# A change to a kernel

A Trainium2 kernel in Tile. Each change is traced through the code before it is run; then its result is given, and at the end why.

## The inputs

From the reference program:

~~~python
D_MODEL = 1024
BATCH = 1
SEQ = 2048
DEPTH = 1
HEAD_DIM = 64
A_Q_HEADS = 8
A_KV_HEADS = 2
A_WINDOW = 128
B_GROUPS = ((128, 1), (512, 4), (2048, 16))
B_HEADS_PER_GROUP = 8
A_WIDTH = A_Q_HEADS * HEAD_DIM
B_WIDTH = B_HEADS_PER_GROUP * HEAD_DIM
N_BRANCHES = 2
N_BUCKETS = 32
MAX_DISTANCE = 1024
REL_HEADS = A_Q_HEADS + len(B_GROUPS) * B_HEADS_PER_GROUP
PROJ_SIZES = (A_WIDTH, A_KV_HEADS * HEAD_DIM, A_KV_HEADS * HEAD_DIM,
              len(B_GROUPS) * B_WIDTH, len(B_GROUPS) * B_WIDTH, len(B_GROUPS) * B_WIDTH,
              A_WIDTH, B_WIDTH, N_BRANCHES * D_MODEL)
IN_WIDTH = sum(PROJ_SIZES)
EPS = 1e-6
NEG_INF = -1e30
kernel_name = "hybrid_gated_window_dilated_attention_block"
_drawn_inputs = setup_inputs
def setup_inputs(seed: int = 0) -> dict:
    key = jax.random.key(seed)
    ks = jax.random.split(key, 16)
    f32 = jnp.float32
    x = jax.random.normal(ks[0], (BATCH, SEQ, D_MODEL), f32)
    norm_gain = 1.0 + 0.02 * jax.random.normal(ks[1], (DEPTH, D_MODEL), f32)
    w_in = jax.random.normal(ks[2], (DEPTH, D_MODEL, IN_WIDTH), f32) * D_MODEL ** -0.5
    q_norm_a = 1.0 + 0.02 * jax.random.normal(ks[3], (DEPTH, HEAD_DIM), f32)
    k_norm_a = 1.0 + 0.02 * jax.random.normal(ks[4], (DEPTH, HEAD_DIM), f32)
    q_norm_b = 1.0 + 0.02 * jax.random.normal(ks[5], (DEPTH, HEAD_DIM), f32)
    k_norm_b = 1.0 + 0.02 * jax.random.normal(ks[6], (DEPTH, HEAD_DIM), f32)
    sink_a = 0.5 * jax.random.normal(ks[7], (DEPTH, A_Q_HEADS), f32)
    rel_bias = 0.5 * jax.random.normal(ks[8], (N_BUCKETS, REL_HEADS), f32)
    w_branch_a = jax.random.normal(ks[9], (DEPTH, A_WIDTH, D_MODEL), f32) * A_WIDTH ** -0.5
    w_branch_b = jax.random.normal(ks[10], (DEPTH, B_WIDTH, D_MODEL), f32) * B_WIDTH ** -0.5
    b_merge = 0.1 * jax.random.normal(ks[11], (DEPTH, N_BRANCHES, D_MODEL), f32)
    w_out = jax.random.normal(ks[12], (DEPTH, D_MODEL, D_MODEL), f32) * D_MODEL ** -0.5
    return {"x": x, "norm_gain": norm_gain, "w_in": w_in, "q_norm_a": q_norm_a,
            "k_norm_a": k_norm_a, "q_norm_b": q_norm_b, "k_norm_b": k_norm_b,
            "sink_a": sink_a, "rel_bias": rel_bias, "w_branch_a": w_branch_a,
            "w_branch_b": w_branch_b, "b_merge": b_merge, "w_out": w_out}
def setup_inputs(seed=0):
    import zlib
    import numpy as np
    out = dict(_drawn_inputs(seed))
    spreads = {}
    factors = {'norm_gain': 8.0,
     'q_norm_a': 8.0,
     'k_norm_a': 8.0,
     'q_norm_b': 8.0,
     'k_norm_b': 8.0,
     'sink_a': 8.0,
     'rel_bias': 3.027,
     'b_merge': 8.0}
    for name, (base, spread) in spreads.items():
        noise = np.random.default_rng([zlib.crc32(name.encode()), seed]).standard_normal(out[name].shape)
        drawn = base * np.exp(spread * noise) if base else spread * noise
        out[name] = jnp.asarray(drawn.astype(out[name].dtype))
    for name, factor in factors.items():
        out[name] = (out[name] * factor).astype(out[name].dtype)
    return out
~~~

## The kernel

This version passes the check below. Parts that the changes do not touch are left out, as marked.

~~~python
from contextlib import ExitStack
import heapq
import numpy as np
import concourse.bass as bass
import concourse.tile as tile
from concourse import mybir
from concourse.masks import make_identity
F32 = mybir.dt.float32
F16 = mybir.dt.float16
I32 = mybir.dt.int32
AF = mybir.ActivationFunctionType
OP = mybir.AluOpType
# ... lines 13 to 15 left out
S = 2048
D = 1024
NT = S // 128
NCH = D // 128
# ... lines 20 to 26 left out
SE = S + 256
NG = 12
def unit_order():
    us = [("A", 0, 0)]
    for p in range(4):
        us.append(("B", p, 1))
        if p == 0:
            us.append(("A", 1, 0))
        us.append(("B", p, 2))
        us.append(("B", p, 0))
    return us
UNITS = unit_order()
NU = len(UNITS)
NPAIR = 8 * NU
EVAC = (0.015, 0.025, 0.11)
NORM = (0.028, 0.14, 0.324, 0.63, 0.748, 0.908, 0.972, 1.155, 1.24)
LS = 2.899
LAGS = {'A': (-0.03, 0, 0.017, 0.142, 0.274, 0.354, 0.434), 'B': (-0.156, -0.001, 0.06, 0.2, 0.32, 0.456, 0.556)}
LV = {'A': 1.065, 'B': 1.829}
OUT = 0.007
A_MERGE = (0.085, 0.224, 0.51, 0.59, 1.398, 0.699)
B_MERGE = (-0.037, 0.133, 0.333, 0.507, 0.665, 0.991)
Y_PART = (-0.02, 0.571, 0.797, 0.981, 1.031)
GATE = (-0.062, 0.084, 0.255)
W_STEP = (0.1, 0.6, 1.9, 0.445, 4.186, 0.117, 0.301)
W_MAX = (3.542, 3.596)
G_PREP = (5.907,)
# ... lines 54 to 62 stand in the diff
X_G = (7.5, 15.282, 45.87)
X_GP = (2.1, 5.694, 7.094, 7.694, 8.894, 10.194)
X_GS = 6.5
X_W = (14.0, 38.0, 48.0, 1.1, 4.8, 5.2, 6.3, 0.6, 50.255)
X_TH = (0.8, 2.173, 3.5)
XT_BUFS = 14
KQ_BUFS = 6
VT_BUFS = 10
PT_BUFS = 4
N_BIAS_A = 384
N_BIAS_B = 256
def block_kernel(tc, x, w_units, w_gate, w_mrg, w_out, w_bra, w_brk, gain, qkg, sink, bias_a, bias_b, b_merge, out):
    nc = tc.nc
    V = nc.vector
    A = nc.scalar
    G = nc.gpsimd
    T = nc.tensor
    es = ExitStack()
    cst = es.enter_context(tc.tile_pool(name="cst", bufs=1))
    xs = ExitStack()
    xp = xs.enter_context(tc.tile_pool(name="xp", bufs=1, side="right"))
    wps = ExitStack()
    wp = wps.enter_context(tc.tile_pool(name="wp", bufs=2, side="right"))
    sm = es.enter_context(tc.tile_pool(name="sm", bufs=4))
    us = es.enter_context(tc.tile_pool(name="us", bufs=1))
# ... lines 88 to 92 left out
    dr = es.enter_context(tc.tile_pool(name="dr", bufs=1, space=DRAM))
# ... lines 94 to 98 left out
    XH = xp.tile([128, NCH, SE], F16, name="XH")
    XL = xp.tile([128, NCH, SE], F16, name="XL")
# ... lines 101 to 117 left out
    def split_tiles(u):
        wfull[u] = [wp.tile([128, 3584], F16, name=f"w{k}") for k in "hl"]
        return [t[:, :3072].rearrange("p (a b) -> p a b", b=384) for t in wfull[u]]
    def w_load(u, parts=(0, 1, 2, 3)):
        if u not in wtiles:
            wtiles[u] = [raw_tile()]
        raw = wtiles[u][0]
        src, n = (w_units[u], 384) if u < NU else (w_mrg[u - NU], 256)
        for i in parts:
            nc.sync.dma_start(out=raw[:, 2 * i:2 * i + 2, :n], in_=src[:, 2 * i:2 * i + 2, :])
    held = [False, True]
# ... lines 129 to 131 left out
        held[0] = held[1]
# ... lines 133 to 136 left out
        held[0] = False
# ... lines 138 to 148 left out
    def w_square(u, i):
        raw = wtiles[u][0]
# ... lines 151 to 153 left out
        c = slice(2 * i, 2 * i + 2)
        A.activation(wtiles[u][2][:, c, :n], raw[:, c, :n], AF.Square, accum_out=wtiles[u][3][:, i:i + 1])
    def w_sum(u):
        ps = norm_sum(wtiles[u][3][:])
        if ps is None:
            return False
        wtiles[u][3] = ps
    def w_pow(u):
        raw, wh, wl, ps = wtiles[u]
        s, inv = norm_pow(ps)
        wtiles[u] = [raw, s, inv, wh, wl]
    def w_hi(u, i):
        n = 384 if u < NU else 256
        raw, s, inv, wh, wl = wtiles[u]
        c = slice(2 * i, 2 * i + 2)
        A.activation(wh[:, c, :n], raw[:, c, :n], AF.Copy, scale=s[:])
    def w_lo(u, i):
        n = 384 if u < NU else 256
        raw, s, inv, wh, wl = wtiles[u]
        c = slice(2 * i, 2 * i + 2)
        V.scalar_tensor_tensor(wl[:, c, :n], raw[:, c, :n], s[:], wh[:, c, :n], OP.mult, OP.subtract)
# ... lines 175 to 186 left out
    def rs_guess(a, n):
        y = sm.tile([128, 10], F32, name="rs_y")
        A.activation(y[:, :n], a, AF.Ln)
        A.activation(y[:, :n], y[:, :n], AF.Exp, scale=-0.5)
# ... lines 191 to 203 left out
    zd = [dr.tile([2, S, 132], F32, name=f"zd{p}") for p in range(4)]
    ytd = dr.tile([8, 128, S], F32, name="ytd")
    gtd = [dr.tile([128, S], F32, name=f"gtd{c}") for c in range(2)]
    mgd = dr.tile([2, 8, 128, S], F32, name="mgd")
    ymx = us.tile([128, 32], F32, name="ymx")
    ys, yi = {}, {}
    main = ExitStack()
    gps = ExitStack()
    gp = gps.enter_context(tc.tile_pool(name="gp", bufs=1, side="right"))
    pj_p = main.enter_context(tc.tile_pool(name="pj", bufs=2, space=PSUM))
    s_p = main.enter_context(tc.tile_pool(name="sp", bufs=3, space=PSUM))
    pt_p = main.enter_context(tc.tile_pool(name="pt", bufs=1, space=PSUM))
    norm_bank = [lambda: pt_p.tile([128, 512], F32, name="pt")]
    pv_p = main.enter_context(tc.tile_pool(name="pv", bufs=2, space=PSUM))
    order = ExitStack()
    order.enter_context(tc.manual_schedule())
    def tproj(ps, wh, wl, c0, q, nch=NCH, XHt=XH, XLt=XL, ch0=0):
        for f in tproj_list(ps, wh, wl, c0, q, nch, XHt, XLt, ch0):
            f()
    def tproj_list(ps, wh, wl, c0, q, nch=NCH, XHt=XH, XLt=XL, ch0=0):
        n = 3 * nch
        ts = slice(512 * q, 512 * q + 512)
        out = []
        for ch in range(ch0, ch0 + nch):
            for w, xx in ((wh, XHt), (wh, XLt), (wl, XHt)):
                i = len(out)
                out.append(lambda w=w, xx=xx, ch=ch, i=i: T.matmul(
# ... lines 231 to 233 left out
    def g_load(c, raw=None):
        if raw is None:
            raw = sp0.tile([128, NCH, 128], F32, name="graw", bufs=2)[:]
        nc.sync.dma_start(out=raw, in_=w_gate[c])
        gw[c] = [raw]
    def g_square(c):
        gh = sp0.tile([128, NCH, 128], F16, name="gh", bufs=2)
        gl = sp0.tile([128, NCH, 128], F16, name="gl", bufs=2)
# ... lines 242 to 244 left out
    def g_sum(c):
        ps = norm_sum(gw[c][3][:], 1)
        if ps is None:
            return False
        gw[c][3] = ps
    def g_pow(c):
        raw, gh, gl, ps = gw[c]
# ... lines 252 to 254 left out
        gw[c] = (gh, gl, ih, raw, s)
    def g_hi(c):
        gh, gl, ih, raw, s = gw[c]
        A.activation(gh[:], raw, AF.Copy, scale=s[:])
    def g_lo(c):
        gh, gl, ih, raw, s = gw[c]
        V.scalar_tensor_tensor(gl[:], raw, s[:], gh[:], OP.mult, OP.subtract)
# ... lines 262 to 267 left out
    def gate_steps(ps, c, q, ih, m):
        th = []
        def tanh():
            th.append(gp.tile([128, 512], F32, name="yo", bufs=3))
            if m is None:
                A.activation(th[0][:], ps[:], AF.Tanh, scale=ih[:])
            else:
                i = 8 * (m % 2) + m // 2
                A.activation(th[0][:], ps[:], AF.Tanh, bias=bmh[:, i:i + 1], scale=ih[:])
        def gate():
            if m is None:
# ... lines 279 to 281 left out
        def store():
            d = gtd[c][:] if m is None else mgd[m % 2, m // 2]
            nc.sync.dma_start(out=d[:, 512 * q:512 * q + 512], in_=th[0][:])
            done.add(("gt", c, q))
        return tanh, gate, store
    heap, seq = [], [0]
    def at(t, f, *args):
        seq[0] += 1
        heapq.heappush(heap, (t, seq[0], f, args))
    now = [0.0]
    def until(t):
        while heap and heap[0][0] <= t:
            now[0], _, f, args = heapq.heappop(heap)
            f(*args)
    def chain(steps):
        steps = sorted(steps, key=lambda e: e[0])
        done = [0]
        def go(k):
            if done[0] < k or steps[k][1](*steps[k][2:]) is False:
# ... lines 301 to 303 left out
        for k, e in enumerate(steps):
            at(e[0], go, k)
    st = ExitStack()
    sp0 = st.enter_context(tc.tile_pool(name="sp0", bufs=1))
# ... lines 308 to 311 left out
    GT, ISIG, NSIG = [], [], []
# ... lines 313 to 326 left out
    def x_square(t):
# ... lines 328 to 330 left out
        jk = sp0.tile([128, D], F16, name="jk")
# ... lines 332 to 338 left out
        xss[g] = sm.tile([128, 4], F32, name="xr")
# ... lines 340 to 346 left out
    def gain_scale():
# ... lines 348 to 351 left out
        gp2.append(ucol())
        gi2.append(ucol())
# ... lines 354 to 360 left out
    def x_hi(t, h):
        A.activation(XH[:, 4 * h:4 * h + 4, 128 * t:128 * t + 128], xps[t, h][:], AF.Copy)
    def x_lo(t, h):
        ts = slice(128 * t, 128 * t + 128)
        V.tensor_tensor(XL[:, 4 * h:4 * h + 4, ts], xps[t, h][:], XH[:, 4 * h:4 * h + 4, ts], OP.subtract)
        done.add(("x", t, h))
    def x_again(t, X):
        G.tensor_copy(X[:, :, S + 128 * t:S + 128 * t + 128], X[:, :, 128 * t:128 * t + 128])
    def head_gain(b):
# ... lines 370 to 379 left out
        GT.append(g)
        ISIG.append(isig)
        NSIG.append(nsig)
# ... lines 383 to 393 left out
    for t in range(NT):
# ... lines 395 to 406 left out
        if t < 2:
            for k in range(2):
                at(ready_time(t) + 1.0 + 1.2 * k, x_again, t, (XH, XL)[k])
# ... lines 410 to 423 left out
    def stream(pos, share, mm):
        for k, m in enumerate(mm):
            until(pos + share * k / len(mm))
            m()
        return pos + share
    pos = 0
    for q in range(4):
        ready = ready_time(4 * q + 3) + .1
        pos = max(pos, ready)
        until(pos)
        assert all(("x", t, h) in done for t in range(4 * q, 4 * q + 4) for h in range(2))
        for c in range(2):
            mm, after = g_step(c, q)
            pos = stream(pos, 5.2, mm)
            for k, f in enumerate(after):
                at(pos + X_TH[k], f)
    until(1e9)
    st.close()
    A.preload_act_table_set("natural_log_exp_and_others")
    wk = main.enter_context(tc.tile_pool(name="wk", bufs=2, reuse_waits="tile"))
    bp = main.enter_context(tc.tile_pool(name="bp", bufs=1, reuse_waits="tile"))
    def xclass(X, g, r):
        return X[:].rearrange("p c (j d) -> p c d j", d=DIL[g])[:, :, r, :]
    class Unit:
        def __init__(self, u):
# ... lines 449 to 455 left out
            else:
                self.nq, self.nk, self.nv = 2, 2, 2
                self.d = DIL[self.g]
                self.n = S // self.d // 128
# ... lines 460 to 474 left out
        def bias_load(self):
            big = self.u % 2 == 0
            b = bp.tile([128, 4, N_BIAS_A] if big else [128, 4, 128], F32, name=f"b{self.u % 2}")
# ... lines 478 to 485 left out
    def subset(X, g, r, c, aligned):
        o = 128 * c if aligned else (128 * c or S // DIL[g]) - 64
        return xclass((XH, XL)[X], g, r)[:, :, o:o + 128]
    class Pair:
# ... lines 490 to 493 left out
        def matmuls(self, i):
# ... lines 495 to 497 left out
            for a, b, aligned in ((0, 128, True), (128, 384, False)) if un.shift else ((0, 384, True),):
                h, lo = subset(0, un.g, r, c, aligned), subset(1, un.g, r, c, aligned)
                k = 0
                for ch in range(NCH):
                    for lhs, rhs in ((h, un.wh), (h, un.wl), (lo, un.wh)):
                        out.append(lambda lhs=lhs, rhs=rhs, ch=ch, a=a, b=b, k=k: T.matmul(
# ... lines 504 to 506 left out
        def plan(self, e):
# ... lines 508 to 510 left out
            steps = (self.square, self.stats, self.newton, self.scale, self.gain, self.hi, self.lo, self.swap, self.turn)
            for d, f in zip(NORM, steps):
                at(e[1] + d, f)
        def evac_qk(self, i):
# ... lines 515 to 517 left out
            A.activation(self.rw[:, n * i:n * i + n], self.ps[i][:, :n], AF.Copy)
        def v_hi(self, i):
# ... lines 520 to 523 left out
            if un.shift and self.subsets[i][1] == 0:
                vt = wk.tile([128, 2, 130], F16, name="vw", bufs=4)
            else:
                vt = wk.tile([128, 2, 130], F16, name="vt", bufs=VT_BUFS)
            G.memset(vt[:, :nv, HD:HD + 1], 2.0 ** -14)
            A.activation(vt[:, :nv, 0:HD], psv, AF.Copy, scale=VSC)
            self.vt[i] = vt, psv
        def v_lo(self, i):
            vt, psv = self.vt[i]
            nv = self.un.nv
            V.scalar_tensor_tensor(vt[:, :nv, 66:130], psv, VSC, vt[:, :nv, 0:HD], OP.mult, OP.subtract)
            self.un.v[self.subsets[i]] = vt
        def square(self):
            n = 2 * self.nh * HD
            self.sp = wk.tile([128, 2, 6, 2, HD], F16, name="spl")
# ... lines 539 to 550 left out
        def scale(self):
# ... lines 552 to 560 left out
        def hi(self):
            n = 2 * self.nh
            self.q = self.rw[:, :n * HD].rearrange("p (s h e) -> p s h e", s=2, e=HD)
            A.activation(self.sp[:, :, :self.nh, 0, :], self.q, AF.Copy)
        def lo(self):
            sp, nh = self.sp, self.nh
            V.tensor_tensor(sp[:, :, :nh, 1, :], self.q, sp[:, :, :nh, 0, :], OP.subtract)
# ... lines 568 to 571 left out
        def turn(self):
            for i, s in enumerate(self.subsets):
                if self.un.shift and s[1] == 0:
                    kq = wk.tile([128, 6, 128], F16, name="kq0", bufs=3)
                else:
                    kq = wk.tile([128, 6, 128], F16, name="kq", bufs=KQ_BUFS)
                nc.sync.dma_start_transpose(out=kq[:], in_=self.sp[:, i].rearrange("p a b c -> p (a b c)"))
                self.un.kq[s] = kq
    class Item:
        def __init__(self, un, r, i, h0):
# ... lines 582 to 584 left out
            if un.kind == "A":
                cs = [c for c in (i - 1, i, i + 1) if 0 <= c < n]
                self.keys = [((0, c), 0, 128) for c in cs]
                self.b0 = 128 * (cs[0] - i + 1)
            elif n == 1:
                cs = [0]
                self.keys = [((r, 0), 0, 128)]
                self.b0 = 64
            else:
                cs = [i, (i + 1) % n]
                self.keys = [((r, i), 0 if i else 64, 128), ((r, (i + 1) % n), 0, 128 if i + 1 < n else 64)]
                self.b0 = self.p0 = 0 if i else 64
            self.segs = [(r, c) for c in cs]
            self.W = sum(b - a for _, a, b in self.keys)
            self.width = 128 * len(cs)
        def plan(self, s):
            un = self.un
            steps = (self.room, self.logits, self.maxima, self.exps, self.hi, self.lo, self.turn)
# ... lines 603 to 640 left out
        def maxima(self):
# ... lines 642 to 644 left out
            for j in range(2):
                V.tensor_tensor_reduce(out=self.pv[:, j, self.p0:self.p0 + W], in0=self.sv[j],
                                       in1=un.bias[:, self.h0 + j, self.b0:self.b0 + W],
                                       scale=ISIG[un.br][:], scalar=3.0e38, op0=OP.add, op1=OP.min,
                                       accum_out=self.stat(j))
        def exps(self):
            for j in range(2):
                v = self.pv[:, j, self.p0:self.p0 + self.W]
                A.activation(v, v, AF.Exp, bias=self.stat(j), scale=-1.0)
        def hi(self):
            n = 2 * len(self.segs)
            self.sp = wk.tile([128, 1536], F16, name="p2", bufs=3)[:, :256 * n]
            A.activation(self.sp[:, :128 * n], self.pr, AF.Copy, scale=PSC)
        def lo(self):
            n = 2 * len(self.segs)
            V.scalar_tensor_tensor(self.sp[:, 128 * n:], self.pr, PSC, self.sp[:, :128 * n], OP.mult, OP.subtract)
        def turn(self):
            n = 2 * len(self.segs)
            pt = wk.tile([128, 1536], F16, name="pt16", bufs=PT_BUFS)[:, :256 * n]
# ... lines 664 to 666 left out
        def values(self):
            un, n = self.un, len(self.segs)
            self.po = pv_p.tile([128, 2, 72], F32, name="pv")
            for j in range(2):
                vh = 0 if un.kind == "A" else j
                for k, (p, c0, w) in enumerate(((self.ph, 0, HD + 1), (self.ph, 66, HD), (self.pl, 0, HD + 1))):
                    for s, key in enumerate(self.segs):
# ... lines 674 to 683 left out
        def out(self, T0):
            un = self.un
            if un.kind == "A":
# ... lines 687 to 689 left out
                A.activation(un.t[q][:, b, self.h0:self.h0 + 2, 0:65], self.po[:, :, 0:65], AF.Copy)
                if b == 3 and self.h0 == 2:
                    a_merge(T0, un, un.t[q], q)
            elif un.g == 0:
                q, b = divmod(self.i, 2)
                A.activation(un.t[q][:, 0, b, :, 0:65], self.po[:, :, 0:65], AF.Copy)
                if b == 1:
                    b_merge_q(T0, un, un.t[q], q)
            else:
                A.activation(self.z[:, :, 0:65], self.po[:, :, 0:65], AF.Copy)
# ... lines 700 to 706 left out
    class YPart:
        def __init__(self, chunk, q, y):
            self.chunk, self.q, self.y = chunk, q, y
        def load(self):
# ... lines 711 to 715 left out
        def plan(self, t):
            steps = [(t + d, f) for d, f in zip(Y_PART, (self.load, self.turn, self.gate, self.top, self.store))]
# ... lines 718 to 727 left out
        def gate(self):
            held[0] = False
            if self.chunk > 1:
                A.activation(self.o[:], self.ps[:], AF.Copy)
# ... lines 732 to 739 left out
        def store(self):
            nc.sync.dma_start(out=ytd[self.chunk, :, 512 * self.q:512 * self.q + 512], in_=self.o[:])
# ... lines 742 to 745 left out
        def max2(self):
            ps = norm_sum(self.m[:], 1)
            if ps is None:
# ... lines 749 to 752 left out
    def a_merge(t, un, za, q):
# ... lines 754 to 758 left out
        def exponents():
            V.tensor_tensor(n2[:], nm, nsnk[:, 4 * j:4 * j + 4].unsqueeze(1).to_broadcast(sh), OP.min)
            V.tensor_tensor(e1[:], n2[:], nm, OP.subtract)
# ... lines 762 to 770 left out
        def product(c):
            y = wk.tile([128, 4, 2, HD], F32, name="ya")
            hs = slice(2 * c, 2 * c + 2)
# ... lines 774 to 779 left out
    def b_merge_q(t, un, zz, q):
# ... lines 781 to 789 left out
        def exponents():
            V.tensor_tensor(mn[:], nm[:, 0], nm[:, 1], OP.min)
            V.tensor_tensor(mn[:], mn[:], nm[:, 2], OP.min)
            V.tensor_tensor(e[:], mn[:].unsqueeze(1).to_broadcast([128, 3, 2, 2]), nm, OP.subtract)
# ... lines 794 to 806 left out
        def sums():
# ... lines 808 to 814 left out
        for d, f in zip(B_MERGE, (collect, exponents, exps, factors, products, sums)):
# ... lines 816 to 821 left out
    def piece_load(u, k):
        if k < 4:
            nc.sync.dma_start(out=pre[u][1], in_=w_bra[k])
        else:
            h, i = divmod(k - 4, 2)
            nc.sync.dma_start(out=pre[u][1].rearrange("p (a b) -> p a b", b=512), in_=w_out[h, :, 4 * i:4 * i + 4, :])
    def piece_square(u, k, half):
        v = pre[u][1][:, 1024 * half:1024 * half + 1024]
        A.activation(v, v, AF.Square, accum_out=psq[:, 2 * k + half:2 * k + half + 1])
    scales = {}
    def piece_sum():
        scales[0] = norm_sum(psq[:], 16)
        return scales[0] is not None
# ... lines 835 to 865 left out
    for q in range(4):
        for k in range(2):
            fill.setdefault(NPAIR + 2 * q + k, []).append((mg_step, 0, q, k))
    un, nxt = None, 0.0
    t = 0
    while t < NPAIR or heap or any(k >= t for k in fill):
        u, j = divmod(t, 8)
        steps = [(f, args) for f, *args in fill.pop(t, [])]
# ... lines 874 to 894 left out
        pos = t
        for share, f, i, args in streams:
            until(pos)
            if args is None:
# ... lines 899 to 901 left out
            for k, m in enumerate(mm):
                until(pos + share * k / len(mm))
                m()
            pos += share
            for k, a in enumerate(after):
                at(pos + GATE[k], a)
        until(t + .999)
        t += 1
    main.close()
    gps.close()
    PROD = (("A11", 0), ("S1", 2), ("A12", 1), ("S2", 0), ("S4", 2), ("S3", 0), ("A22", 0))
    MM, MM1 = 2.59, 1.335
    tl = ExitStack()
# ... lines 915 to 921 stand in the diff
    SH, SL = ([big(k)[:].rearrange("p (j c n) -> p j c n", j=4, c=4) for _ in range(2)] for k in "hl")
    t3s = ExitStack()
# ... lines 924 to 929 stand in the diff
        return t3p.tile([128, 512], F32, name="t4", bufs=3)
    def bank():
        return ps_p.tile([128, 512], F32, name="fps")
    (sb, ib), (so, io) = (scales[k] for k in "bo")
    ysg, yig, msc, bnd, i_o = (ucol() for _ in range(5))
    def y_scale():
        m = sm.tile([128, 1], F32, name="ym")
        V.tensor_reduce(m[:], ymx[:, 8:32], AX.X, OP.max)
        V.tensor_tensor(m[:], m[:], m[:], OP.mult)
        return m
    def y_scales(ps):
# ... lines 941 to 950 left out
    def s_build(q, ch):
        a, b = slice(512 * q, 512 * q + 512), slice(1024 + 512 * q, 1536 + 512 * q)
        h11, l11, h12, l12 = XH[:, ch, a], XL[:, ch, a], XH[:, 4 + ch, a], XL[:, 4 + ch, a]
        h21, l21, h22, l22 = XH[:, ch, b], XL[:, ch, b], XH[:, 4 + ch, b], XL[:, 4 + ch, b]
        r = {}
        def split(j, s):
            A.activation(SH[q][:, j, ch, :], s, AF.Copy)
            V.tensor_tensor(SL[q][:, j, ch, :], s, SH[q][:, j, ch, :], OP.subtract)
        def new(k, a, b, op):
            r[k] = t3()
# ... lines 961 to 963 left out
        def hi(j, k):
            A.activation(SH[q][:, j, ch, :], r[k][:], AF.Copy)
        def lo(j, k):
            V.tensor_tensor(SL[q][:, j, ch, :], r[k][:], SH[q][:, j, ch, :], OP.subtract)
        return ((0, lambda: new(0, l21, l22, OP.add)), (1, lambda: new(1, h21, h22, OP.add)),
                (2, lambda: more(1, r[0][:], OP.add)), (2.1, lambda: hi(0, 1)),
                (3, lambda: new(5, l11, l21, OP.subtract)), (4, lambda: new(3, h11, h21, OP.subtract)),
                (5, lambda: more(3, r[5][:], OP.add)), (5.1, lambda: hi(2, 3)), (6, lambda: lo(0, 1)),
                (7, lambda: new(2, r[1][:], h11, OP.subtract)), (8, lambda: more(2, l11, OP.subtract)),
                (8.1, lambda: hi(1, 2)), (9, lambda: lo(2, 3)),
                (10, lambda: new(4, h12, r[2][:], OP.subtract)), (11, lambda: more(4, l12, OP.add)),
                (11.1, lambda: hi(3, 4)), (12, lambda: lo(1, 2)), (13, lambda: lo(3, 4)))
    SJ = {"S1": 0, "S2": 1, "S3": 2, "S4": 3}
    def xform(f, lo, ch, q):
        X = (XH, XL)[lo]
        if f[0] == "S":
            return (SH, SL)[lo][q][:, SJ[f], ch, :]
        c, t0 = ch + 4 * (f != "A11"), 512 * q + 1024 * (f == "A22")
        return X[:, c, t0:t0 + 512]
    def w_sums(b11, b12, b21, b22, like, tile):
        t = [like(tile()), b12] + [like(tile()) for _ in range(2)]
        def f1():
            V.tensor_tensor(t[0], b12, b11, OP.subtract)
        def f2():
            V.tensor_tensor(t[1], b22, b12, OP.subtract)
        def f3():
            V.tensor_tensor(t[2], t[1], b11, OP.add)
        def f4():
            V.tensor_tensor(t[3], b21, t[2], OP.subtract)
        return (b11, t[0], b21, t[2], b22, t[1], t[3]), (f1, f2, f3, f4)
    def forms(srcs, hi, lo, scale, i):
        A.activation(hi(i), srcs[i], AF.Copy, scale=scale)
    def w_ready(dc, b, n):
        u = NU + dc
        def square(i):
            raw = wtiles[u][0]
            if i == 0:
                wtiles[u].append(sm.tile([128, 4], F32, name="wsq"))
            A.activation(t2()[:].rearrange("p (c n) -> p c n", c=2), raw[:, 2 * i:2 * i + 2, :256], AF.Square,
                         accum_out=wtiles[u][1][:, i:i + 1])
        def total():
            wtiles[u].append(norm_sum(wtiles[u][1][:]))
        def power():
            raw, _, ps = wtiles[u]
            s, inv = norm_pow(ps)
            wtiles[u] = [raw, s, inv]
            wtiles[u, "im"] = im = ucol()
            V.tensor_scalar(im[:], inv[:], 0.5 / SX, gp2[0][:], OP.mult, OP.mult)
        at(b, w_load, u)
        for i in range(4):
            at(b + 6.8 + 1.3 * i, square, i)
        at(n, total)
        at(n + .6, power)
    def s_prep(dc, b):
        u = NU + dc
        r = []
        def split():
            raw, s, inv = wtiles[u]
            wtiles[u] += split_tiles(u)
            wh, wl = (w[:].rearrange("p (f c n) -> p f c n", f=7, c=4) for w in wfull[u])
            v = raw[:, :, :256]
            srcs, sums = w_sums(v[:, 0:4, 0:128], v[:, 0:4, 128:256], v[:, 4:8, 0:128], v[:, 4:8, 128:256],
                                lambda t: t[:].rearrange("p (c n) -> p c n", c=4), t4)
            wtiles[u, "forms"] = wh, wl
            r.extend((s, srcs, sums, wh, wl))
        def hi(i):
            s, srcs, _, wh, _ = r
            A.activation(wh[:, i], srcs[i], AF.Copy, scale=s[:])
        def lo(i):
            s, srcs, _, wh, wl = r
            V.scalar_tensor_tensor(wl[:, i], srcs[i], s[:], wh[:, i], OP.mult, OP.subtract)
        at(b, split)
        for i in range(4):
            at(b + .01 + 1.2 * i, lambda i=i: r[2][i]())
        for k, i in enumerate((0, 2, 4, 1, 5, 3, 6)):
            at(b + .3 + WS * k, hi, i)
            at(b + 1.1 + WS * k, lo, i)
    def std_prep(dc, b):
        u = NU + dc
        def part(i, k):
            if (u, "n") not in wtiles:
                wtiles[u, "n"] = 1
                wtiles[u] += split_tiles(u)
            (w_hi, w_lo)[k](u, i)
        for i in range(4):
            at(b + 1.2 * i, part, i, 0)
            at(b + 1.0 + 1.2 * i, part, i, 1)
    def m_store(t, k, dc, t0):
        nc.sync.dma_start(out=mgd[k, dc, :, t0:t0 + 512], in_=t)
    def m_gate(dst, src, dc, k, im, t0, d):
        at(now[0] + d, lambda: A.activation(dst, src, AF.Tanh, bias=bmh[:, 8 * k + dc:8 * k + dc + 1], scale=im[:]))
        at(now[0] + d + .8, lambda: A.activation(dst, dst, AF.Identity, bias=ones[:, 0:1]))
        at(now[0] + d + 1.3, m_store, dst, k, dc, t0)
    class Std:
        def __init__(self, dc, k, q):
            self.dc, self.k, self.q, self.n, self.mm_us = dc, k, q, 1, 5.18
        def mm(self, i):
            w = wtiles[NU + self.dc]
            self.ps = bank()
            return tproj_list(self.ps, w[3], w[4], 128 * self.k, self.q)
        def after(self, i):
            t = t2()
            m_gate(t[:], self.ps[:], self.dc, self.k, std_im(self.dc), 512 * self.q, .2)
    class Seven:
# ... lines 1068 to 1072 left out
        def after(self, i):
            b, r = self.b, self.r
            if i == 0:
                self.copy(0, b[0])
            elif i == 1:
                self.copy(2, b[2])
            elif i == 2:
                self.sum(0, b[1])
            elif i == 3:
                self.copy(1, b[0])
            elif i == 4:
                self.sum(1, b[2])
            elif i == 5:
                self.sum(2, b[0])
# ... lines 1087 to 1093 stand in the diff
            self.add(r, b)
            self.out(j, r, 1.0)
        def scale(self):
            return 1.0
        def add(self, r, b):
            at(now[0] + .2, lambda: V.tensor_tensor(r[:], b[:], r[:], OP.add))
    class GateS(Seven):
        n, mm_us = 7, MM
        def __init__(self, dc, q):
            self.dc, self.q, self.b, self.r = dc, q, {}, {}
        def matmuls(self, i, ps, fresh):
# ... lines 1105 to 1107 left out
            for ch in range(4):
                for w, lo in ((wh, 0), (wh, 1), (wl, 0)):
                    k = len(out)
                    out.append(lambda w=w, lo=lo, ch=ch, k=k: T.matmul(
                        ps[:], lhsT=w[:, i, ch, :], rhs=xform(f, lo, ch, self.q),
# ... lines 1113 to 1117 left out
        def last(self, b):
            t = t2()
            m_gate(t[:], b[:], self.dc, 0, wtiles[NU + self.dc, "im"], 512 * self.q + 1024, .2)
    class SiluS(GateS):
# ... lines 1122 to 1124 left out
        def scale(self):
            return wtiles[NU + self.dc, "im"][:]
        def add(self, r, b):
            at(now[0] + .2, lambda: V.scalar_tensor_tensor(r[:], b[:], self.scale(), r[:], OP.mult, OP.add))
        def silu(self, src, n, t0, d, own):
            im = wtiles[NU + self.dc, "im"]
            c, k = self.c0 + n, 4 * (self.c0 + n) + t0 // 512
            y, th = t2(), t2()
            g = th
            nc.sync.dma_start(out=y[:], in_=ytd[c, :, t0:t0 + 512])
            if own:
                at(now[0] + d, lambda: A.activation(th[:], src[:], AF.Tanh))
                at(now[0] + d + .8, lambda: V.scalar_tensor_tensor(src[:], th[:], 1.0, src[:], OP.add, OP.mult))
                at(now[0] + d + 1.6, lambda: G.tensor_tensor(y[:], src[:], y[:], OP.mult))
# ... lines 1139 to 1142 left out
            at(now[0] + d, lambda: A.activation(th[:], src[:], AF.Tanh, scale=im[:]))
            at(now[0] + d + .8, lambda: V.scalar_tensor_tensor(g[:], th[:], 1.0, src[:], OP.add, OP.mult))
# ... lines 1145 to 1151 left out
            self.silu(b, 0, 512 * self.q + 1024, .2, False)
    pos = [0.0]
    def emit(g, i):
        until(pos[0])
        mm = g.mm(i)
        us = g.mm_us
        for k, m in enumerate(mm):
            until(pos[0] + us * k / len(mm))
            m()
        pos[0] += us
        until(pos[0])
# ... lines 1163 to 1265 stand in the diff
            for h in range(2):
                t0 = 128 * s + 1024 * h
                nc.sync.dma_start(out=y[h], in_=ytd[4 * k:4 * k + 4, :, t0:t0 + 128].rearrange("c p t -> p c t"))
        def sums(n):
            if n == 0:
                y = r[0]
                a11, a12, a21, a22 = y[0][:, 0:2], y[0][:, 2:4], y[1][:, 0:2], y[1][:, 2:4]
                u, v = (t2()[:].rearrange("p (s c n) -> p s c n", s=2, c=2) for _ in range(2))
                r[1] = (a11, u[:, 0], a12, u[:, 1], v[:, 1], v[:, 0], a22)
                r[2] = ((u[:, 0], a21, a22, OP.add), (u[:, 1], u[:, 0], a11, OP.subtract),
                        (v[:, 1], a12, u[:, 1], OP.subtract), (v[:, 0], a11, a21, OP.subtract))
            o, a, b, op = r[2][n]
            V.tensor_tensor(o, a, b, op)
        def hi(i):
            yf[s, k, i] = f = yp.tile([128, 2, 2, 128], F16, name=f"y{k}")
            A.activation(f[:, 0], r[1][i], AF.Copy, scale=ysg[:])
# ... lines 1282 to 1299 stand in the diff
    rt = ExitStack()
    rp = rt.enter_context(tc.tile_pool(name="rp", bufs=1, side="right", reuse_waits="tile"))
    WO = rp.tile([128, 7, 2, 4, 512], F16, name="WO")
    def wo_load(i):
        nc.sync.dma_start(out=WO[:, i], in_=wod[:, i])
    def g_tiles(s, k):
        for h in range(2):
            for d in range(2):
                gt[s, k, h, d] = t = rp.tile([128, 4, 128], F32, name="g", bufs=16)
                t0 = 128 * s + 1024 * h
                nc.sync.dma_start(out=t[:], in_=mgd[k, 4 * d:4 * d + 4, :, t0:t0 + 128].rearrange("c p t -> p c t"))
    class Branch(Seven):
# ... lines 1312 to 1314 left out
        def matmuls(self, i, ps, fresh):
            w, y = [wbf(self.k, x) for x in range(2)], yf[self.s, self.k, i]
            out = []
            for p in range(4):
                for c in range(2):
                    for wl, yl in ((0, 0), (0, 1), (1, 0)):
                        n = len(out)
                        out.append(lambda p=p, c=c, wl=wl, yl=yl, n=n: T.matmul(
# ... lines 1323 to 1340 left out
                self.merge(1, 0, 1.0)
                m_build(self.s, now[0])
    def m_build(s, b):
        r = {}
        def sums(n):
            if n == 0:
                a11, a12, a21, a22 = (gt[s, 0, h, d][:] for h in range(2) for d in range(2))
                s1, s2, s3, s4_ = (gt[s, 1, h, d][:] for h in range(2) for d in range(2))
                r[1] = (a11, s1, a12, s2, s4_, s3, a22)
                r[2] = ((s1, a21, a22, OP.add), (s2, s1, a11, OP.subtract),
                        (s4_, a12, s2, OP.subtract), (s3, a11, a21, OP.subtract))
# ... lines 1352 to 1358 stand in the diff
            V.scalar_tensor_tensor(f[:, 1], r[1][i], msc[:], f[:, 0], OP.mult, OP.subtract)
        d = M_AT[min(max(s, 1), 7) if s in (0, 7) else 2]
        for n in range(4):
            at(b + d[0] + d[1] * n, sums, n)
        for n, i in enumerate(range(7)):
            at(b + d[2] + d[3] * n, hi, i)
            at(b + d[2] + 1.0 + d[3] * n, lo, i)
    class Out(Seven):
        n, mm_us = 7, MM
        def __init__(self, s):
            self.s, self.b, self.r, self.x = s, {}, {}, {}
        def load(self, hn):
            for h, n in hn:
                self.x[h, n] = t = rp.tile([128, 512], F32, name="xr", bufs=6)
                t0 = 128 * self.s + 1024 * h
                nc.sync.dma_start(out=t[:], in_=x[t0:t0 + 128, 512 * n:512 * n + 512])
        def matmuls(self, i, ps, fresh):
            m = mf[self.s, i]
            out = []
            for p in range(4):
                for ml, wl in ((0, 0), (0, 1), (1, 0)):
                    k = len(out)
                    out.append(lambda p=p, ml=ml, wl=wl, k=k: T.matmul(
# ... lines 1382 to 1384 left out
        def put(self, h, n, b, store=False):
            t = self.x[h, n]
            at(now[0] + .2, lambda: V.scalar_tensor_tensor(t[:], b[:], i_o[:], t[:], OP.mult, OP.add))
            if store:
                t0 = 128 * self.s + 1024 * h
                at(now[0] + 1.0, lambda: nc.sync.dma_start(
                    out=out[t0:t0 + 128, 512 * n:512 * n + 512], in_=t[:]))
        def after(self, i):
            b = self.b
            for h, n, k, store in (((0, 0, 0, False),), ((1, 1, 2, False),), ((0, 0, 1, True),), ((0, 1, 0, False),),
                                   ((0, 1, 2, True),), ((1, 1, 0, True),), ((1, 0, 0, True),))[i]:
                self.put(h, n, b[k], store)
    g_tiles(0, 0)
    b0 = pos[0]
    outs = [Out(s) for s in range(8)]
    def AB(s):
        p = pos[0]
# ... lines 1402 to 1409 stand in the diff
        run(Branch(s, 1))
    AB(0)
    at(pos[0] + 9, outs[0].load, ((0, 0), (1, 1), (0, 1), (1, 0)))
    AB(1)
    for s in range(8):
        p = pos[0]
        if s < 6:
            at(p + .1, g_tiles, s + 2, 0)
            y_build(s + 2, 0, p + 5.0)
            y_build(s + 2, 1, p + 14.0)
        if s < 7:
# ... lines 1421 to 1426 stand in the diff
    pos[0] += .3
    flush()
    until(1e9)
    order.close()
    rt.close()
    tl.close()
    es.close()
def _t5_bucket(rel):
    half, exact = 16, 8
    n = np.abs(rel)
    nf = np.maximum(n, exact).astype(np.float64)
    large = exact + (np.log(nf / exact) / np.log(1024 / exact) * (half - exact)).astype(np.int64)
    large = np.minimum(large, half - 1)
    return (rel > 0).astype(np.int64) * half + np.where(n < exact, n, large)
def _bias_index(width, half, stride):
    q = np.arange(128)[:, None]
# ... lines 1443 to 1452 left out
def _layout(x, norm_gain, w_in, q_norm_a, k_norm_a, q_norm_b, k_norm_b, sink_a, rel_bias,
            w_branch_a, w_branch_b, b_merge, w_out):
# ... lines 1455 to 1462 left out
    w_brk = wb.reshape(2, 2, 2, 128, 1024)
    w_bra = wb.reshape(4, 128, 2048)
    wo = np.stack([_rows(w_out[0][:, 512 * h:512 * h + 512]) for h in range(2)])
# ... lines 1466 to 1473 left out
    return [x[0], w_units, w_gate, w_mrg, wo, w_bra, w_brk, norm_gain, qkg, sink_a, bias_a, bias_b, bm]
_INS = ["x", "w_units", "w_gate", "w_mrg", "w_out", "w_bra", "w_brk", "gain", "qkg", "sink", "bias_a", "bias_b", "b_merge"]
def kernel(**inputs):
# ... lines 1477 to 1480 left out
    for name, a in zip(_INS, _layout(**{k: np.asarray(v) for k, v in inputs.items()})):
        a = np.ascontiguousarray(a)
        arrays[f"in_{name}_dram"] = a
        args.append(nc.dram_tensor(f"in_{name}_dram", a.shape, mybir.dt.from_np(a.dtype), kind="ExternalInput").ap())
    args.append(nc.dram_tensor("out_0_dram", (S, D), F32, kind="ExternalOutput").ap())
# ... lines 1486 to 1488 left out
    return r.results[0]["out_0_dram"].reshape(1, S, D)
~~~

## The check

Each version is built for the chip and then run in the instruction-level simulator with its race detector on. The run must end, and the outputs must be finite and agree with the reference within bounds. A version can fail by a data race, a semaphore race, a deadlock, NaN or inf, wrong values, a read of memory that it has not written, or a refusal by the build. The simulator fills memory that was never written with NaN and refuses most reads of bytes that still belong to an earlier tile. Tile gives a tile its slot at its first write; tiles of one tag take their slots in the order in which the code first writes them, while other ready work may be reordered; a deadlock over slots is found when the kernel is built.

## Change 1, to the kernel above

~~~diff
--- before.py
+++ after.py
@@ -54,9 +54,9 @@
 N_PREP = (5.948, 6.756, 7.277)
 Y_MAX = (0.02, 0.445, 0.485)
 S_AT = (0.2, 44.0)
-P_AT, P_STEP, PS, Y_AT, WS = 100.0, 26.0, 2.2, 10.6, 2.0
+P_AT, P_STEP, PS, Y_AT, WS, WF = 100.0, 13.0, .9, 11.3, 2.0, 15.9
 Y_S = 4.0
-M_AT = {1: (2.6, 1.0, 5.0, 1.6), 2: (2.6, 1.0, 11.0, 3.0), 7: (2.6, .7, 3.5, 1.9)}
+M_AT = {1: (2.6, 1.0, 5.0, 1.6), 2: (2.6, 1.0, 6.5, 2.2), 7: (2.6, .7, 3.5, 1.9)}
 X_SQ = (5.098, 1.401, 9.651, 2.051)
 X_CH = (9.3, 2.65, 1.024, 0.955, 1.155, 1.305)
 X_ST = (1.3, 0.179)
@@ -915,7 +915,7 @@
     ps_p = tl.enter_context(tc.tile_pool(name="fps", bufs=8, space=PSUM, reuse_waits="tile"))
     held[1] = False
     norm_bank[0] = lambda: ps_p.tile([128, 512], F32, name="fps")
-    tp = tl.enter_context(tc.tile_pool(name="tp", bufs=9, reuse_waits="tile"))
+    tp = tl.enter_context(tc.tile_pool(name="tp", bufs=7, reuse_waits="tile"))
     sp4 = tl.enter_context(tc.tile_pool(name="sp4", bufs=2, reuse_waits="tile"))
     def big(k):
         return sp4.tile([128, 8192], F16, name=f"big{k}")
@@ -924,6 +924,8 @@
     t3p = t3s.enter_context(tc.tile_pool(name="t3p", bufs=7, reuse_waits="tile"))
     def t2():
         return tp.tile([128, 512], F32, name="t2")
+    def r2():
+        return tp.tile([128, 512], F32, name="r2", bufs=3)
     def t3():
         return t3p.tile([128, 512], F32, name="t3")
     def t4():
@@ -1087,7 +1089,7 @@
             else:
                 self.last(b[0])
         def copy(self, j, b):
-            self.r[j] = t2()
+            self.r[j] = r2() if j == 2 else t2()
             at(now[0] + .2, lambda: A.activation(self.r[j][:], b[:], AF.Copy, scale=self.scale()))
         def sum(self, j, b):
             r = self.r[j]
@@ -1163,103 +1165,114 @@
         now[0] = pos[0]
         g.after(i)
     pending = []
+    def late():
+        if pending:
+            emit(*pending.pop(0))
     def run(g):
         emit(g, 0)
-        if pending:
-            emit(pending.pop(), 6)
-        if g.n == 7:
-            for i in range(1, 6):
-                emit(g, i)
-            pending.append(g)
+        if g.n == 1:
+            late()
+            return
+        emit(g, 1)
+        late()
+        emit(g, 2)
+        emit(g, 3)
+        late()
+        emit(g, 4)
+        pending.extend(((g, 5), (g, 6)))
     def flush():
-        if pending:
-            emit(pending.pop(), 6)
+        while pending:
+            late()
     for q in range(2):
         for ch in range(4):
             for d, f in s_build(q, ch):
                 at(S_AT[q] + 8.8 * ch + .62 * d, f)
     SEQ = ((8, 0), (8, 1), (3, 0), (3, 1), (9, 0), (9, 1), (4, 0), (4, 1), (10, 0), (10, 1),
-           (5, 0), (6, 0), (5, 1), (6, 1))
+           (5, 0), (5, 1), (6, 0), (6, 1))
     GR = 18.13
     first = 16 * 5.18
     w_ready(2, .5, 21.0)
     std_prep(2, 23.0)
     ready = 31.0
     for dc, free in ((8, -2.3), (3, 0), (9, 2), (4, 4), (10, 6), (5, 8), (6, 10)):
-        b = max(first + GR * free + .3, ready + 22.0)
+        b = max(first + GR * free + (WF if free > 0 else .3), ready + 22.0)
         w_ready(dc, ready, b - 2.5)
         s_prep(dc, b)
         ready = b + 1.2 + 7 * WS
-    w_ready(7, max(ready, first + GR * 11), first + GR * 13 - 4.0)
-    std_prep(7, first + GR * 13 + .5)
+    w_ready(7, max(ready, first + GR * 11), first + GR * 12 + WF - 3.0)
+    std_prep(7, first + GR * 12 + WF)
     ym = []
     at(first + GR * Y_AT, lambda: ym.append(y_scale()))
     at(first + GR * Y_AT + 4, lambda: ym.append(norm_sum(ym[0][:], 1)))
     at(first + GR * Y_AT + 5, lambda: y_scales(ym[1]))
     wbd = dr.tile([2, 2, 128, 7168], F16, name="wbd")
     wod = dr.tile([128, 7, 2, 4, 512], F16, name="wod")
-    def piece(j, b):
-        raw = []
+    def piece(j, m, b):
+        raw, r = [], []
         k, c = divmod(j, 2)
+        sc = sb if j < 4 else so
+        PO = (0, 2, 4, 1, 5, 3, 6)
+        def tile():
+            return t3p.tile([128, 256], F32, name="pc", bufs=7)
         def load():
             for h in range(2):
                 for n in range(2):
-                    t = t3()
-                    cs = slice(512 * n, 512 * n + 512)
-                    src = w_brk[k, h, c, :, cs] if j < 4 else w_out[n, :, 4 * h + j - 4, :]
+                    t = tile()
+                    cs = slice(512 * n + 256 * m, 512 * n + 256 * m + 256)
+                    src = w_brk[k, h, c, :, cs] if j < 4 else w_out[n, :, 4 * h + j - 4, 256 * m:256 * m + 256]
                     nc.sync.dma_start(out=t[:], in_=src)
                     raw.append(t[:])
-        r = []
         def sums():
-            r.append(w_sums(*raw, lambda t: t[:], t3))
-        PO = (0, 2, 4, 1, 5, 3, 6)
+            r.append(w_sums(*raw, lambda t: t[:], tile))
         def place(x, i):
-            n = 2 * (PO.index(i) % 4)
-            return (XH, XL)[x][:, n:n + 2, S:SE]
-        def two(v):
-            return v.rearrange("p (a b) -> p a b", b=256)
-        sc = sb if j < 4 else so
+            return (XH, XL)[x][:, (PO.index(i) + 7 * (2 * j + m)) % 8, S:SE]
+        def store(x, i):
+            o = 1024 * i + 512 * c + 256 * m
+            d = wbd[k, x, :, o:o + 256] if j < 4 else wod[:, i, x, j - 4, 256 * m:256 * m + 256]
+            nc.sync.dma_start(out=d, in_=place(x, i))
         def hi(i):
-            A.activation(place(0, i), two(r[0][0][i]), AF.Copy, scale=sc[:])
+            A.activation(place(0, i), r[0][0][i], AF.Copy, scale=sc[:])
             store(0, i)
         def lo(i):
-            V.scalar_tensor_tensor(place(1, i), two(r[0][0][i]), sc[:], place(0, i), OP.mult, OP.subtract)
+            V.scalar_tensor_tensor(place(1, i), r[0][0][i], sc[:], place(0, i), OP.mult, OP.subtract)
             at(now[0] + .1, store, 1, i)
-        def store(x, i):
-            d = wbd[k, x, :, 1024 * i + 512 * c:1024 * i + 512 * c + 512] if j < 4 else wod[:, i, x, j - 4, :]
-            nc.sync.dma_start(out=two(d), in_=place(x, i))
-        at(b, load)
-        at(b + 6, sums)
+        at(b - 5.0, load)
+        at(b, sums)
         for f in range(4):
-            at(b + 6.01 + 1.2 * f, lambda f=f: r[0][1][f]())
+            at(b + .01 + .8 * f, lambda f=f: r[0][1][f]())
         for n, i in enumerate(PO):
-            at(b + 6.3 + PS * n, hi, i)
-            at(b + 7.5 + PS * n, lo, i)
-    for j in range(8):
-        piece(j, P_AT + P_STEP * j)
+            at(b + .9 + PS * n, hi, i)
+            at(b + 1.9 + PS * n, lo, i)
+    for j in range(16):
+        piece(j // 2, j % 2, P_AT + P_STEP * j)
     WB = [None, None]
     def wbf(k, x):
         return WB[k][x][:, :7168].rearrange("p (f c m n) -> p f c m n", f=7, c=2, m=4)
     def wb_load(k):
-        WB[k] = [big(x) for x in "hl"]
+        if WB[k] is None:
+            WB[k] = [big(x) for x in "hl"]
         for a, b in ((0, 4), (4, 7)):
             for x in range(2):
                 nc.sync.dma_start(out=WB[k][x][:, 1024 * a:1024 * b], in_=wbd[k, x, :, 1024 * a:1024 * b])
-    at(first + GR * 12 + .2, wb_load, 0)
+    at(first + GR * 13 + 8.5, wb_load, 0)
     for dc in (1, 2):
         for q in range(4):
             for k in range(2):
                 run(Std(dc, k, q))
+    until(pos[0])
+    t3s.close()
+    t3s = ExitStack()
+    t3p = t3s.enter_context(tc.tile_pool(name="t3q", bufs=1, reuse_waits="tile"))
     for dc, q in SEQ:
         run(GateS(dc, q) if dc < 8 else SiluS(dc - 8, q))
-    emit(Std(7, 0, 0), 0)
-    flush()
+    run(Std(7, 0, 0))
+    run(Std(7, 1, 0))
     until(pos[0])
     t3s.close()
     yp = tl.enter_context(tc.tile_pool(name="yp", bufs=8, reuse_waits="tile"))
-    wb_load(1)
+    WB[1] = [big(x) for x in "hl"]
     yf, gt, mf = {}, {}, {}
-    def y_build(s, k, b):
+    def y_build(s, k, b, b0=None):
         r = {}
         def load():
             r[0] = y = [WB[k][h][:, 7168:].bitcast(F32).rearrange("p (c t) -> p c t", c=4) for h in range(2)]
@@ -1282,18 +1295,22 @@
         def lo(i):
             f = yf[s, k, i]
             V.scalar_tensor_tensor(f[:, 1], r[1][i], ysg[:], f[:, 0], OP.mult, OP.subtract)
-        at(b, load)
+        at(b if b0 is None else b0, load)
         for n in range(4):
             at(b + Y_S + .4 * n, sums, n)
         for n, i in enumerate((0, 1, 2, 3, 4, 5, 6)):
             at(b + Y_S + .9 + .7 * n, hi, i)
             at(b + Y_S + 1.7 + .7 * n, lo, i)
-    y_build(0, 0, pos[0] + 1.0)
-    y_build(0, 1, pos[0] + 10.0)
-    for q in range(4):
+    y_build(0, 0, pos[0])
+    y_build(0, 1, pos[0] + 8.0, pos[0] + .01)
+    until(pos[0] + .02)
+    wb_load(1)
+    p = pos[0]
+    for q in range(1, 4):
         for k in range(2):
-            if q or k:
-                run(Std(7, k, q))
+            run(Std(7, k, q))
+    y_build(1, 0, pos[0] + 6.0, p + 20.0)
+    y_build(1, 1, pos[0] + 14.0, p + 20.1)
     until(pos[0])
     wps.close()
     xs.close()
@@ -1352,7 +1369,7 @@
             o, a, b, op = r[2][n]
             V.tensor_tensor(o, a, b, op)
         def hi(i):
-            mf[s, i] = f = rp.tile([128, 2, 4, 128], F16, name="mf", bufs=9)
+            mf[s, i] = f = rp.tile([128, 2, 4, 128], F16, name="mf", bufs=8)
             A.activation(f[:, 0], r[1][i], AF.Copy, scale=msc[:])
         def lo(i):
             f = mf[s, i]
@@ -1402,8 +1419,6 @@
         at(p + (4.0 if s else 1.0), g_tiles, s, 1)
         if s == 0:
             at(p + 9, g_tiles, 1, 0)
-            y_build(1, 0, p + 6.0)
-            y_build(1, 1, p + 15.0)
             for i in range(7):
                 at(p + 2.0 + 5.5 * i, wo_load, i)
         run(Branch(s, 0))
@@ -1421,6 +1436,8 @@
             d = 24.0 if s < 6 else 2.0
             at(p + d, outs[s + 1].load, ((0, 0), (1, 1)))
             at(p + (d if s < 6 else 15.5), outs[s + 1].load, ((0, 1), (1, 0)))
+        if s == 6:
+            flush()
         run(outs[s])
         if s < 6:
             AB(s + 2)
~~~

### Trace

**1. Diff, hunk by hunk.**
- Constants: `P_AT, P_STEP, PS, Y_AT, WS, WF` and `M_AT[2]` move build times.
- `tp` goes from 9 to 7 `t2` slots. New tag `r2` has 3 slots of 2 KiB, and `copy` puts `r[2]` there.
- `run`, `late`, `flush`: products 5 and 6 of each group are both deferred. `SEQ` swaps two entries.
- `WF` moves the weight splits. Pieces become 16 half pieces using tag `pc` and `place` indices mod 8.
- `wb_load(0)` is later. `t3p` is closed and reopened as `t3q`.
- `y_build` gains `b0`, and the s=1 builds move ahead of the branches. `mf` goes from 9 to 8 slots. A `flush()` is added at `s == 6`.

**2. Closing `t3p` early.** Is any `t3` or `t4` tile still in use at the close?
- The 16 Std steps end at 16 × 5.18 = 82.88.
- `s_build` ends at 44 + 26.4 + 8.06 = 78.46.
- The split for dc 8 is at b = 53, and its last `lo` is at 53 + 1.1 + 12 = 66.1.
- The next split (dc 3) is at 90.2, and the first piece load is at 95. Both find the rebound `t3p`, since `t4` and `tile` read that variable when called.

The early close strands nothing.

**3. Weight slots (`wp`, bufs=2).** Does a split start before the old weights are last read?
- Run n starts at 82.88 + 18.13n − 5.18 for n ≥ 1. Its deferred product 6 from the previous group ends 15.54 later.
- dc 9 replaces dc 8: last read by 82.88 + 36.26 + 10.36 = 129.5, split at 135.04.
- dc 4 splits at 172.24, after dc 3 ends at 165.8. Its last `lo` is at 185.34 and its run starts at 186.48.
- dc 6 splits at 283.84. Form 6 is finished at 296.94, after its run starts at 295.26, but form 6 is used much later.
- dc 7 splits at `first + GR * 12 + WF`, after dc 5's last read at +10.36.

The slots hold.

**4. Pieces.** Seven `pc` slots hold 4 raw tiles and 3 sums. The next load comes 8 after b, while the last `lo` is at b + 1.9 + 5.4 = b + 7.3. `place` writes a 256-wide column block `S:SE`, which matches [128, 256]. The last branch piece stores near 198 and the last output piece near 302. `wb_load(0)` is at 327. These are in order.

**5. `big` slots.** `WB[0]` takes the `SH[0]` slots at 327. Group (6,0) reads S3 as its product 5, third in run 13, ending near 321. `WB[1]` comes after `run(Std(7, 0, 0))` and `run(Std(7, 1, 0))`, whose `late()` calls emit products 5 and 6 of (6,1). Both are clear.

**6. `mf` with 8 slots.** In emitted order `mf[7,6]` is first written while `mf[6,5]` still holds a slot. After the flush at s=6, `hi(6)` falls about 14.9 later, while outs[6] product 5 is emitted about 18.1 later. Is this a cycle? That product needs the read of `b[0]` after product 3, which is queued earlier, and outs[7]'s products 0 and 1, whose forms are built earlier. ScalarE waits on TensorE, but TensorE needs nothing behind that wait. No cycle is visible in the printed lines.

**7. Spaces and `t2` counts.** `tp` grows by 2 KiB (7 + 3 slots against 9), and `mf` gives back 2 KiB in the last phase. The total cannot be formed. Some `silu` lines are left out, so the count of live `t2` tiles stays open.

**8. Deferred products and the shared bank.** `PROD` sends products 0, 3, 5 and 6 to bank 0. `Out.after` reads `b[0]` after product 0 for (0,0), after 3 for (0,1), after 5 for (1,1) and after 6 for (1,0). Those are running sums in one bank, so the (1,1) read must come between products 5 and 6. The PSUM page of the Trainium skill states that a matmul without `first_mm` adds where the bit is set, so later products change what a later read sees.

The read is not issued at once: `at(now[0] + .2, ...)` places it on the heap, and only a later `until` emits it. Is another product always emitted between 5 and 6?
- Inside `run` the order is 0, 1, previous 5, 2, 3, previous 6, 4. Two products lie between, so this is safe.
- Across the two Std(7) runs, `emit(g, 0)` precedes each `late()`, so Std(7,1,0) separates them.
- Inside `flush`, `while pending: late()` puts 5 and 6 back to back.

**9. The last flush by hand.** After `run(outs[7])`, pending is (outs[7],5), (outs[7],6). `pos[0] += .3` comes before the flush, so it now separates product 4 from product 5.
- `emit(outs[7], 5)` ends at pos = p, sets `now[0] = p`, and `put(1, 1, b[0], True)` goes on the heap at p + .2.
- `emit(outs[7], 6)` starts with `until(p)`, which does not pop it. With k = 0, `until(p + 0)` does not pop it either, and `m()` emits the first matmul into `b[0]`.
- With k = 1, `until(p + 2.59/12)` = p + .216 pops the read.

There are 4 × 3 = 12 matmuls, so exactly one (p=0, high by high) enters the bank before the (1,1) read in program order. Tile orders that read after the write, so there is no race, but the value holds one 128-deep slice of A22 times its weight form. The printed `put` then adds it into `t` and stores rows 1920 to 2047, columns 512 to 1023.

In the earlier `run`, product 5 ended the group and `pos[0] += .3` stood directly before product 6, so the .2 read was emitted first. That gap has been lost.

**10. Could the unseen `mm` lines change this?** Lines 1068 to 1072 are left out. The reads after products 3, 5 and 6 all name `b[0]`, and the partial sums match the seven-product scheme only if the bank accumulates. A fresh bank for product 6 would lose the sum needed for (1,0).

**11. The flush at s=6.** Pending is (Branch(7,1),5) and (…,6). The same adjacency applies if Branch uses the printed `sum(2, b[0])` with delay .2; part of its `after` path is left out. Any damage would reach the merge inputs of s=7 as well.

**12. Weighing.** Builds, slots and reuse trace clean as far as printed, with `t2` pressure open. The certain fault is the back-to-back flush: a dependency-ordered read of `b[0]` taken one matmul late on every schedule. The value is finite but misses by a quarter-depth product over a 128 by 512 block. The forecast is wrong values, with a slot deadlock as the lesser possibility.

Verdict before the run: it gives wrong values (chance of passing: 7 in 100).

### Result

The version deadlocked.

~~~text
DeadlockException: Deadlock detected!
Tile xr_32535 (needed by I-32536, InstDMACopy from kernel.py::1391) is waiting for a slot of tag 'xr' (without tag= or offset=, a tile's tag is its name) of pool 'rp' (bufs=6); all of that tag's slots are held by xr_32147, xr_32149, xr_32151, xr_32425, xr_32427, xr_32533.
If the tiles on a line above must be live at the same time, raise bufs= for their tag or give some of them another tag.
  line 1503, in kernel: with tile.TileContext(nc, schedule_with_timeline_sim=True) as tc:
~~~

## Trying a fix

The fourth tile of `outs[7].load`, `xr_32535`, waits at `p + 15.5` of `s == 6`. Three held tiles fit `outs[6]`, and `xr_32425`, `xr_32427` and `xr_32533` are the earlier ones of `outs[7]`. Only (0,0) of `outs[6]` has been stored. Its (0,1) store follows product 4 by 1.0. The new `flush()` puts two branch products before five of 2.59: likely 2 × 1.335 + 12.95 + 1.0 = 16.62, so the store stands behind the waiting load on `nc.sync`. The load must follow that store; a later time suffices, without more buffers. One neighbouring slip needs mending: steps 8 and 9's adjacent products in `flush`; `mf[7,6]`, written before product 5 of `outs[6]`, is moved behind it as well.

~~~diff
--- before.py
+++ after.py
@@ -57,5 +57,5 @@
 P_AT, P_STEP, PS, Y_AT, WS, WF = 100.0, 13.0, .9, 11.3, 2.0, 15.9
 Y_S = 4.0
-M_AT = {1: (2.6, 1.0, 5.0, 1.6), 2: (2.6, 1.0, 6.5, 2.2), 7: (2.6, .7, 3.5, 1.9)}
+M_AT = {1: (2.6, 1.0, 5.0, 1.6), 2: (2.6, 1.0, 6.5, 2.2), 7: (2.6, .7, 3.5, 3.0)}
 X_SQ = (5.098, 1.401, 9.651, 2.051)
 X_CH = (9.3, 2.65, 1.024, 0.955, 1.155, 1.305)
@@ -1184,4 +1184,5 @@
         while pending:
             late()
+            pos[0] += .3
     for q in range(2):
         for ch in range(4):
@@ -1436,5 +1437,5 @@
             d = 24.0 if s < 6 else 2.0
             at(p + d, outs[s + 1].load, ((0, 0), (1, 1)))
-            at(p + (d if s < 6 else 15.5), outs[s + 1].load, ((0, 1), (1, 0)))
+            at(p + (d if s < 6 else 20.5), outs[s + 1].load, ((0, 1), (1, 0)))
         if s == 6:
             flush()
~~~

With two gaps of .3 the (0,1) store falls near 17.22, or 19.73 if a branch product takes 2.59; the load at 20.5 follows both and precedes its use near 29. The gap also puts the .2 read before product 6. The step 3.0 writes `mf[7,6]` after product 5, yet each form precedes its product. No space changes. The remaining risk is wrong values or a race in left-out lines, which the build failure hid. Chance of passing: 80 in 100.

The patched version passed the check.

The pass confirms that moving the load after the store cures the slot cycle; it was not run on a chip. The load is emitted 5.0 later, counted from `p`; the two gaps also move its use .6 later. No run tested the `flush` gap or the `M_AT` step alone. "written before product 5" is true of emission order; a reused slot still waits for the old tile's read. The 1.335 rests on left-out lines, but 2.59 also puts the store past 15.5.

## Why change 1 failed

A tile waits for a slot of its tag, as the message says; the printed order decides whether that wait can end. Under `tc.manual_schedule()`, loads and stores of `xr` are both `nc.sync.dma_start`, so a load emitted ahead of the store that frees its slot can never get it.

Before the change one deferred `Branch` product stood ahead of product 4. At a likely `MM1` the (0,1) store was emitted at 1.335 + 12.95 + 1.0 = 15.285, just ahead of the load.

On a chip. The build stops while the instructions are being ordered, so no program exists and nothing reaches a chip.

The trace in hindsight. No step visited `xr`. Step 1 listed "A `flush()` is added at `s == 6`", step 6 followed it only for `mf`, and step 11 only for bank 0. Step 12 then said that "Builds, slots and reuse trace clean as far as printed", without counting a tag whose load times are fixed from `p`. The line `at(p + (d if s < 6 else 15.5), ...)` against the table in `Out.after` showed it.

The fault of steps 9 and 11 was not run, since the build stopped first. The patched version does not have that adjacency: `pos[0] += .3` inside `flush` puts the read at .2 before the next product. Step 12 ranked that value fault above a slot deadlock, which the build meets first.

For `mf`, step 6 found no cycle, and no run showed one. The larger `M_AT` step removes a wait on a read emitted later; the result does not show that it was needed.

To carry over. When a change inserts or defers work ahead of events scheduled at fixed offsets, recount each tag's slots there. Where the emitted order is kept, a tile's first write must not stand ahead, on one queue, of the use that releases the slot it needs; across queues such a wait is harmless unless it closes a cycle.
